# A change to a kernel

A Trainium2 kernel in raw Bass. Each change is traced through the code before it is run; then its result is given, and at the end why.

## The inputs

From the reference program:

~~~python
D_MODEL = 1024
BATCH = 1
SEQ = 256
DEPTH = 1
SSD_INNER = D_MODEL
SSD_HEAD_DIM = 64
SSD_HEADS = SSD_INNER // SSD_HEAD_DIM
SSD_GROUPS = 4
SSD_STATE = 128
SSD_CHUNK = 128
SSD_CONV = 4
SSD_BC = SSD_GROUPS * SSD_STATE
SSD_CONV_CH = SSD_INNER + 2 * SSD_BC
DT_MIN = 0.001
DT_MAX = 0.1
ATT_HEAD_DIM = 64
ATT_HEADS = D_MODEL // 128
ATT_INNER = ATT_HEADS * ATT_HEAD_DIM
Q_BLOCK = 128
N_GROUPS = 4
EXPERTS_PER_GROUP = 4
N_EXPERTS = N_GROUPS * EXPERTS_PER_GROUP
TOP_K = 2
EXPERT_FF = D_MODEL // 2
IN_SIZES = (SSD_INNER, SSD_CONV_CH, SSD_HEADS, ATT_INNER, ATT_INNER, ATT_INNER, ATT_HEADS, D_MODEL, D_MODEL)
N_IN = sum(IN_SIZES)
N_MOD = 6
DEEPNORM_ALPHA = (2 * DEPTH) ** 0.25
DEEPNORM_BETA = (8 * DEPTH) ** -0.25
LN_EPS = 1e-5
DEPTH_2 = 2
HEAD_DIM = 64
ROPE_THETA = 10000.0
NORM_EPS = 1e-6
QUERY_BLOCK = 128
N_MEM = 256
SWA_HEADS = 8
SWA_KV_HEADS = 2
SWA_WINDOW = 128
NSA_HEADS = 8
NSA_KV_GROUPS = 2
NSA_CMP_BLOCK = 32
NSA_CMP_STRIDE = 16
NSA_SEL_BLOCK = 64
def setup_inputs(seed=0):
    out = dict(first_inputs(seed))
    for name, value in second_inputs(seed + 1).items():
        if name != "x":
            out[name + "_2"] = value
    return out
def setup_inputs(seed=0):
    import zlib
    import numpy as np
    out = dict(_drawn_inputs(seed))
    spreads = {}
    factors = {'b_mod': 3.553,
     'conv_b': 5.441,
     'd_skip': 3.688,
     'ssd_norm_w': 4.55,
     'b_router_group': 6.046,
     'b_router_expert': 8.0,
     'swa_sinks_2': 3.651,
     'nsa_pe_k_2': 8.0,
     'mla_q_norm_2': 3.851,
     'norm_xattn_2': 3.464}
    for name, (base, spread) in spreads.items():
        noise = np.random.default_rng([zlib.crc32(name.encode()), seed]).standard_normal(out[name].shape)
        drawn = base * np.exp(spread * noise) if base else spread * noise
        out[name] = jnp.asarray(drawn.astype(out[name].dtype))
    for name, factor in factors.items():
        out[name] = (out[name] * factor).astype(out[name].dtype)
    return out
~~~

## The kernel

This version passes the check below. Parts that the changes do not touch are left out, as marked.

~~~python
from contextlib import ExitStack
import numpy as np
import concourse.bass as bass
from concourse import mybir
F32 = mybir.dt.float32
F32R = mybir.dt.float32r
I32 = mybir.dt.int32
ALU = mybir.AluOpType
ACT = mybir.ActivationFunctionType
AX_X = mybir.AxisListType.X
P = 128
SEQ = 256
TB = SEQ // P
D = 1024
KD = D // P
HALF = 512
# ... lines 17 to 19 left out
SSD_HEADS, SSD_P, SSD_GROUPS, SSD_N = 16, 64, 4, 128
SSD_R = SSD_HEADS // SSD_GROUPS
CONV_TILES = (D + 2 * SSD_GROUPS * SSD_N) // P
CONV_K = 4
FOX_HEADS = 8
# ... lines 25 to 36 left out
HEADS, HD = 8, 64
# ... lines 38 to 40 left out
MLA_Q, MLA_KV, MLA_QK, MLA_ROPE = 384, 256, 96, 32
XH, XD = 4, 128
# ... lines 43 to 54 left out
    def __init__(self, ap, full, free, given=0):
        self.ap, self.full, self.free, self.given = ap, full, free, given
        self.start, self.per, self.uses, self.total = {}, {}, {}, given
    def begin(self, part, per_round):
        self.part, self.start[part], self.per[part], self.uses[part] = part, self.total, per_round, []
# ... lines 60 to 68 left out
    def nth(self, part, name, rnd=0):
        return self.start[part] + rnd * self.per[part] + self.uses[part].index(name) + 1
class Steps:
    def __init__(self, eng, sem):
        self.eng, self.sem, self.base, self.n, self.rnd, self.per = eng, sem, 0, 0, 0, 0
    def begin(self, rnd, per):
        self.n, self.rnd, self.per = 0, rnd, per
    def done(self, ins):
        ins.then_inc(self.sem, 1)
        self.n += 1
    def settle(self):
        self.eng.wait_ge(self.sem, self.base + self.rnd * self.per + self.n)
# ... lines 81 to 84 left out
class Named:
    def __init__(self, sem, **parts):
        self.sem, self.parts, self.start, total = sem, {}, {}, 0
        for part, (rounds, names) in parts.items():
            self.parts[part], self.start[part] = names, total
            total += rounds * len(names)
        self.total = total
    def at(self, part, name, rnd=0):
        names = self.parts[part]
# ... lines 94 to 101 stand in the diff
LAYER_CHUNKS = ([f"in{i}" for i in IN_ORDER] + ["g0", "qb", "kvb", "g1", "g2", "cmp", "g3", "g4", "g5"]
                + ["bra", "brb", "brc", "memk", "out0", "out1", "memv", "xq", "xo"]
                + [f"gu{i}" for i in range(KFF // 2)] + [f"fd{i}" for i in range(6)])
# ... lines 105 to 113 left out
FILLERS = {("fox", 0, 0): ("gs0", 0), ("fox", 0, 1): ("gs0", 1)}
# ... lines 115 to 118 left out
    done = sum(GATE_PARTS_AT[:n])
# ... lines 120 to 142 left out
    place, at, landed = {}, 0, [0] * SLOTS
    for part, (rounds, names) in PARTS.items():
# ... lines 145 to 158 left out
def two_blocks(nc, t, out):
    with ExitStack() as ctx, nc.allow_non_contiguous_dma(reason="small vectors turned onto partitions"):
        def sb(name, shape, dt=F32):
            return ctx.enter_context(nc.sbuf_tensor(name, shape, dt))
        def sem(name):
            return ctx.enter_context(nc.semaphore(name))
# ... lines 165 to 168 left out
        h_rows = sb("h_rows", [P, TB, D])
        h_t_at = -(-nc.sbuf_base // 32) * 32
        h_t = sb("h_t", [P, KD, SEQ])
        ident = sb("ident", [P, P])
        tri = sb("tri", [P, SEQ])
# ... lines 174 to 184 left out
        stage = sb("stage", [P, P])
        c_col = sb("c_col", [P, KD])
        c_act = sb("c_act", [P, KD])
        conv_col = sb("conv_col", [P, CONV_TILES * (CONV_K + 1) + KD])
        bias24 = sb("bias24", [P, SSD_HEADS + FOX_HEADS])
        a_log_b = sb("a_log_b", [P, SSD_HEADS])
        d_skip_b = sb("d_skip_b", [P, SSD_HEADS])
        sp = sb("sp", [P, 6, TB, SSD_HEADS + FOX_HEADS])
        dt_a = sb("dt_a", [P, 5, TB, SSD_HEADS])
# ... lines 194 to 202 left out
        bn = sb("bn", [P, TB, 2, 6])
        mean_var = sb("mean_var", [P, TB, 2])
        square_sum = sb("square_sum", [P, TB])
# ... lines 206 to 211 stand in the diff
        sink_neg = sb("sink_neg", [P, HEADS])
        sink_e = sb("sink_e", [P, 4, HEADS])
        branch_g = sb("branch_g", [P, TB, HEADS * 3])
# ... lines 215 to 223 left out
        first_low = nc.alloc_sbuf_tensor_at("first_low", [P, KD, SEQ], F32R, offset=h_rows_at)
# ... lines 225 to 235 left out
        at = 0
        mod = view(at, 6, D)
        xs = view(at, TB, SSD_HEADS, SSD_P)
        at += 6 * D
        b_mod = view(at, 1, 2 * D)
# ... lines 241 to 257 left out
        BIAS_ROW = P - (len(MOD_CHUNKS) - len(MOD_FIRST)) * (HALF // P)
# ... lines 259 to 285 left out
        at = 0
# ... lines 287 to 323 left out
        at = S_AT + 3072
# ... lines 325 to 337 left out
        high_w.update({name: first_places[i % 2] for i, name in enumerate(FIRST_SPLIT)})
        first_high = view_r("first_high", 6 * D + CONV_TILES * SEQ, KD, SEQ)
# ... lines 340 to 348 left out
            ap = ctx.enter_context(nc.psum_tensor(f"ps_{name}", [P, n * HALF], F32))
            return Bank(ap, sem(f"{name}_full"), sem(f"{name}_free"))
        G0, G1 = bank("g0", 0, 1), bank("g1", 1, 1)
# ... lines 352 to 367 stand in the diff
        landed = [sem(f"landed{s}") for s in range(SLOTS)]
        in_x, in_small, in_ln, in_stage, in_route = (sem(n) for n in ("in_x", "in_small", "in_ln", "in_stage", "in_route"))
        in_c, in_vec = sem("in_c"), sem("in_vec")
        consts = sem("consts")
        stored = sem("stored")
        c_tanh, c_ready = sem("c_tanh"), sem("c_ready")
        sp_exp, sp_ln, sp_abs, sp_one = sem("sp_exp"), sem("sp_ln"), sem("sp_abs"), sem("sp_one")
        conv_done, conv_tanhed = sem("conv_done"), sem("conv_tanhed")
        angle_ready, sines_ready = sem("angle_ready"), sem("sines_ready")
        sums_exp, forget_ready = sem("sums_exp"), sem("forget_ready")
        seg_exp, seg_cut, decay_ready = sem("seg_exp"), sem("seg_cut"), sem("decay_ready")
        conv_ready, xdt_ready = sem("conv_ready"), sem("xdt_ready")
        route_in, route_out = sem("route_in"), sem("route_out")
# ... lines 381 to 387 stand in the diff
        expert_landed = [sem(f"expert_landed_{name}") for name in PAIR_CHUNKS]
        pick_ready, pick_g_ready = sem("pick_ready"), sem("pick_g_ready")
# ... lines 390 to 392 left out
        x_ready = Named(sem("x_ready"), mid=(1, ["x"]), layer=(LAYERS, ["ffn"]))
        squares = Named(sem("squares"), first=(1, ["gy"]), layer=(LAYERS, norms), last=(1, ["out"]))
# ... lines 395 to 401 stand in the diff
        in_layer, in_mem = sem("in_layer"), sem("in_mem")
        mod_parts = sem("mod_parts")
# ... lines 404 to 406 left out
        dve_steps, act_steps, pool_steps = sem("vector_steps"), sem("scalar_steps"), sem("gpsimd_steps")
        used = {}
        def chunk(eng, part, name, rnd=0):
            slot, count, per = PLACE[part, name]
            eng.wait_ge(landed[slot], count + rnd * per)
            return ring[:, slot, :]
        def keys(w, k, n):
            return w[:, 0:k * n].rearrange("p (k n) -> p k n", n=n)
        block = ctx.enter_context(nc.Block())
        @block.tensor
        def _(pe):
            def claim(b, name, rnd=0):
                v = b.turn(name, rnd)
                if not (isinstance(v, int) and v == 0):
                    pe.wait_ge(b.free, v)
# ... lines 422 to 428 left out
            def turned(part, tag, n, rnd=0):
                for r in range(max(0, n - 2), n):
                    b = (X, O)[r % 2]
                    pe.wait_ge(b.free, b.nth(part, f"{tag}{r}", rnd))
            def turn_rows(tag, pieces, rnd=0, size=P, ready={}):
                for r in range(0, len(pieces), 2):
                    if r // 2 in ready:
                        pe.wait_ge(*ready[r // 2])
                    b = (X, O)[r // 2 % 2]
                    claim(b, f"{tag}{r // 2}", rnd)
                    for i, piece in enumerate(pieces[r:r + 2]):
                        for tb in range(TB):
                            ins = pe.transpose(b.ap[0:size, i * SEQ + tb * P:i * SEQ + (tb + 1) * P], piece(tb), ident[:, :])
                    ins.then_inc(b.full, 1)
# ... lines 443 to 451 left out
            def product_rows(part, name, tag, lhs, w, nk, lo, n, rnd=0, last=True, blocks=range(TB)):
                for tb in blocks:
                    b = banks_of(part, tag)[tb]
                    claim(b, tag, rnd)
                    both = passes(lhs, w)
                    for k in range(nk):
                        for i, (x, a) in enumerate(both):
                            ins = pe.matmul(b.ap[:, 0:n], x[:, k, tb * P:(tb + 1) * P], a[:, k, lo:lo + n],
                                            start=k == 0 and i == 0, stop=k == nk - 1 and i == len(both) - 1)
                    ins.then_inc(b.full, 1)
                if last:
                    used[part, name] = (b, tag)
# ... lines 464 to 501 left out
            def turn_probs(part, step, rnd=0):
# ... lines 503 to 510 left out
                ins.then_inc(PT.full, 1)
            def output_step(part, step, v, rnd=0, width=HD):
                tag, kbs = step_tag(step), keys_of(step) // P
                claim(O, tag, rnd)
                pe.wait_ge(PT.free, PT.nth(part, tag, rnd))
# ... lines 516 to 519 left out
                ins.then_inc(O.full, 1)
# ... lines 521 to 532 left out
            pe.wait_ge(c_ready, 1)
            def modulation(i):
                name, b = MOD_CHUNKS[i], mod_bank(i)
                if i in MOD_SUMMED:
                    pe.wait_ge(mod_parts, MOD_SUMMED.index(i) + 1)
                    claim(b, name)
                    pe.matmul(b.ap[:, 0:HALF], tri[:, P:SEQ], mod_cols(i), start=True, stop=False)
                    used["first", name] = (mod_parts, lambda rnd: MOD_SUMMED.index(i) + 1)
                else:
                    w = keys(chunk(pe, "first", name), KD, HALF)
                    claim(b, name)
# ... lines 544 to 577 stand in the diff
            for b in G:
                pe.wait_ge(b.free, b.nth("first", "v"))
            pe.wait_ge(forget_ready, 1)
            attention("first", FOX_STEPS, q_t, lambda s: k_t, lambda s, i, b: v_rows[
                :, b, (2 * (2 * s[1] + i % 2) + i // 2) * HD:(2 * (2 * s[1] + i % 2) + i // 2 + 1) * HD], filler=lambda half: gate_half(*half))
            pe.wait_ge(O.free, O.nth("first", step_tag(FOX_STEPS[-1])))
            turn_rows("fox", [lambda tb, k=k: fox_o[:, tb, k * P:(k + 1) * P] for k in range(KF)])
            turned("first", "fox", 2)
            product_wide("first", "att", fox_ot)
            claim(X, "sums")
            a_in = dt_a[:, 1, :, :].rearrange("p t h -> p (t h)")
            pe.matmul(X.ap[:, 0:32], tri[:, 0:P], a_in, start=True, stop=True)
            pe.matmul(X.ap[:, 32:64], tri[:, P:SEQ], a_in, start=True, stop=True).then_inc(X.full, 1)
# ... lines 591 to 594 left out
            ins.then_inc(O.full, 1)
# ... lines 596 to 619 left out
            pe.wait_ge(O.free, O.nth("first", "b_rows"))
# ... lines 621 to 627 left out
            for c in range(TB):
# ... lines 629 to 635 left out
                ins.then_inc(PT.full, 1)
# ... lines 637 to 642 left out
            pe.wait_ge(rows.sem, rows.at("first", "gy"))
# ... lines 644 to 649 left out
            pe.wait_ge(rows.sem, rows.at("first", "mg"))
# ... lines 651 to 657 left out
            pe.wait_ge(rows.sem, rows.at("first", "h2"))
# ... lines 659 to 754 left out
                pe.wait_ge(rows.sem, rows.at("layer", "mix", l))
# ... lines 756 to 763 left out
                pe.wait_ge(rows.sem, rows.at("layer", "lat", l))
# ... lines 765 to 775 left out
                pe.wait_ge(rows.sem, rows.at("layer", "twice", l))
                turn_rows("nsc", [pair(kc_twice, 0, i) for i in range(4)], l)
                pe.wait_ge(rows.sem, rows.at("layer", "swa", l))
# ... lines 779 to 811 left out
                    pe.wait_ge(probs.sem, probs.at("layer", step_tag(step), l))
# ... lines 813 to 827 left out
                pe.wait_ge(rows.sem, rows.at("layer", "nsa", l))
# ... lines 829 to 840 left out
                        pe.wait_ge(rows.sem, rows.at("layer", "mk", l))
# ... lines 842 to 849 left out
                        pe.wait_ge(rows.sem, rows.at("layer", "blk", l))
# ... lines 851 to 857 left out
                        pe.wait_ge(rows.sem, rows.at("layer", "hcv", l))
# ... lines 859 to 868 left out
                        pe.wait_ge(rows.sem, rows.at("layer", "ob", l))
# ... lines 870 to 874 left out
                        pe.wait_ge(rows.sem, rows.at("layer", "mem", l))
# ... lines 876 to 879 left out
                pe.wait_ge(rows.sem, rows.at("layer", "merged", l))
# ... lines 881 to 885 left out
                pe.wait_ge(rows.sem, rows.at("layer", "xattn", l))
# ... lines 887 to 896 left out
                pe.wait_ge(rows.sem, rows.at("layer", "ffn", l))
# ... lines 898 to 922 left out
        def _(sync):
            last = [None] * SLOTS
            def sources(part, name, rnd):
                def cols(w, lo, n):
# ... lines 927 to 992 left out
            def load_pair(p, q, first=False):
                for j, name in enumerate(PAIR_CHUNKS):
# ... lines 995 to 998 left out
                    sync.dma_start(keys(pair_w[j], w.shape[1], w.shape[2]), w).then_inc(expert_landed[j], 16)
# ... lines 1000 to 1017 left out
            sync.dma_start(out[0].rearrange("(b p) n -> p b n", p=P), h_rows[:, :, :]).then_inc(stored, 16)
            sync.wait_ge(stored, 16)
        @block.gpsimd
        def _(pool):
            st = Steps(pool, pool_steps)
            st.done(pool.memset(ident[:, :], 0.0))
            st.done(pool.memset(tri[:, :], 1.0))
            st.done(pool.memset(causal[:, :], 0.0))
            st.done(pool.memset(cmp_mask[:, :, :], 0.0))
# ... lines 1027 to 1032 stand in the diff
            for i in range(PER_GROUP):
                st.done(pool.memset(back[:, i:i + 1], float(PER_GROUP - i)))
            st.done(pool.affine_select(out=ident[:, :], in_=ident[:, :], compare_op=ALU.not_equal, fill=1.0, base=0,
                                       pattern=[[-1, P]], channel_multiplier=1))
            st.done(pool.affine_select(out=tri[:, :], in_=tri[:, :], compare_op=ALU.is_ge, fill=0.0, base=0,
# ... lines 1038 to 1050 left out
            pool.sem_inc(consts, 1)
# ... lines 1052 to 1068 left out
        def _(act):
            st = Steps(act, act_steps)
            act.wait_ge(in_c, 16)
            act.activation(c_act[:, :], c_col[:, :], ACT.Tanh, scale=0.5).then_inc(c_tanh, 1)
            act.dma_start(stage[0:64, :], t["conv_w"][0].rearrange("j (t p) -> (j t) p", p=P)).then_inc(in_stage, 16)
            act.dma_start(stage[64:80, :], t["conv_b"][0].rearrange("(t p) -> t p", p=P)).then_inc(in_stage, 16)
            act.dma_start(stage[80:88, :], t["ssd_norm_w"][0].rearrange("(t p) -> t p", p=P)).then_inc(in_stage, 16)
            act.dma_start(stage[BIAS_ROW:, :], t["b_mod"][0, 2 * D:].rearrange("(t p) -> t p", p=P)).then_inc(in_stage, 16)
            act.dma_start(b_mod[0:1, :, :].rearrange("p a n -> p (a n)"), t["b_mod"][:, 0:2 * D]).then_inc(in_small, 16)
            act.dma_start(x_rows[:, :, :], t["x"][0].rearrange("(b p) n -> p b n", p=P)).then_inc(in_x, 16)
            for dst, src in ((bias24[:, 0:SSD_HEADS], "dt_bias"), (bias24[:, SSD_HEADS:], "forget_b"), (a_log_b[:, :], "a_log"),
                             (d_skip_b[:, :], "d_skip"), (route_b[:, 0:N_GROUPS], "b_router_group"), (route_b[:, N_GROUPS:], "b_router_expert")):
                act.dma_start(dst, t[src].broadcast_to([P, dst.shape[1]])).then_inc(in_vec, 16)
            act.dma_start(pos_i[:, :], t["positions_2"].rearrange("a (b p) -> p (a b)", p=P)).then_inc(in_vec, 16)
            act.dma_start(route_w[:, :, 0:N_GROUPS], t["w_router_group"][0].rearrange("(k p) n -> p k n", p=P)).then_inc(in_route, 16)
            act.dma_start(route_w[:, :, N_GROUPS:], t["w_router_expert"][0].rearrange("(k p) n -> p k n", p=P)).then_inc(in_route, 16)
            def copy_turned(part, tag, n, dst, rnd=0, size=P):
                for r in range(n):
# ... lines 1087 to 1089 left out
                    act.activation(d, b.ap[0:size, 0:d.shape[1] * SEQ].rearrange("p (k n) -> p k n", n=SEQ), ACT.Copy).then_inc(b.free, 1)
            def take(part, name, dst, func=ACT.Copy, scale=1.0, rnd=0):
                for i, b in enumerate(banks_of(part, name)):
# ... lines 1093 to 1097 left out
                    act.activation(d, src, func, scale=scale).then_inc(b.free, 1)
# ... lines 1099 to 1101 left out
            def make_high(name, rnd, *free, part="layer"):
                slot, count, per = PLACE[part, name]
                act.wait_ge(landed[slot], count + rnd * per)
                for where, value in free:
                    act.wait_ge(where, value)
                n = chunk_size(name)
                act.activation(high_w[name][:, 0:n], ring[:, slot, 0:n], ACT.Copy).then_inc(high_ready.sem, 1)
# ... lines 1109 to 1119 left out
            def exp_step(part, step, rnd=0):
# ... lines 1121 to 1125 left out
                for i in range(4):
                    s = scores[:, n % 2, i, 0:nk]
                    ins = act.activation(s, s, ACT.Exp, bias=neg_max[:, n % 2, i:i + 1], scale=-1.0, accum_out=den[:, n % 4, i:i + 1])
                ins.then_inc(probs.sem, 1)
            def attention(part, steps, rnd=0, filler=None, between={}):
                exp_step(part, steps[0], rnd)
                for n, step in enumerate(steps):
# ... lines 1133 to 1136 left out
                    kb = keys_of(step) // P
                    act.wait_ge(PT.full, PT.nth(part, step_tag(step), rnd))
                    act.activation(probs_t[:, :, 0:kb, :], PT.ap[:, :].rearrange("p (i b n) -> p i b n", i=4, b=2)[:, :, 0:kb, :], ACT.Copy)\
# ... lines 1140 to 1161 stand in the diff
                    make_high(FIRST_SPLIT[FIRST_SPLIT.index(name) + 2], 0, part="first")
            for i in range(4):
# ... lines 1164 to 1169 stand in the diff
            take_first("v", lambda j: v_rows[:, j, :])
            for i in range(2):
                for tb, b in enumerate(G):
                    act.wait_ge(b.full, b.nth("first", f"z{i}"))
                    act.activation(z_silu[:, tb, i * HALF:(i + 1) * HALF], b.ap[:, :], ACT.Tanh, scale=0.5).then_inc(z_tanhed, 1)
                make_high(f"ga{i}", 0, part="first")
# ... lines 1176 to 1179 left out
            def take_gate_half(name, tb):
                b, i = G[tb], int(name[2:])
                act.wait_ge(b.full, b.nth("first", name))
                act.activation(gate_ssd[:, tb, i * HALF:(i + 1) * HALF], b.ap[:, :], ACT.Tanh, scale=0.5).then_inc(b.free, 1)
# ... lines 1184 to 1187 left out
            act.activation(dt_a[:, 4], dt_a[:, 4], ACT.Exp).then_inc(sums_exp, 1)
            act.wait_ge(O.full, O.nth("first", "b_rows"))
            act.activation(b_rows[:, :, :], O.ap[:, :].rearrange("p (g n) -> p g n", n=SSD_N), ACT.Copy).then_inc(O.free, 1)
            for i in range(TB * SSD_GROUPS):
                act.wait_ge(seg_cut, i + 1)
                act.activation(decay[:, i], decay[:, i], ACT.Exp).then_inc(seg_exp, 1)
            take_gate_half("gs1", 0)
            act.wait_ge(S.full, S.nth("first", "states"))
            act.activation(states[:, :, :], S.ap[:, :].rearrange("p (g n) -> p g n", n=SSD_R * SSD_P), ACT.Copy).then_inc(S.free, 1)
# ... lines 1197 to 1200 left out
            for i, name in enumerate(["ln1_g", "ln1_b", "ln2_g", "ln2_b"]):
                act.dma_start(ln_rows[:, i, :], t[name].broadcast_to([P, D])).then_inc(in_ln, 16)
            for i in (6, 7):
                b = mod_bank(i)
                act.wait_ge(b.full, b.nth("first", MOD_CHUNKS[i]))
                act.activation(mod_cols(i), b.ap[:, :], ACT.Copy).then_inc(b.free, 1)
            copy_turned("first", "h2", 4, lambda r: h_t[:, 2 * r:2 * r + 2, :])
            act.wait_ge(route_in, 1)
            act.activation(rt_s[:, 1], rt_s[:, 0], ACT.Exp).then_inc(route_out, 1)
            act.wait_ge(route_in, 2)
            act.activation(rt_s[:, 12, :, 1:2], rt_s[:, 12, :, 0:1], ACT.Exp).then_inc(route_out, 1)
            def take_tokens(at_q):
                for j, b in enumerate((MO, MX)):
                    act.wait_ge(b.full, at_q)
                    act.activation(taken_t[:, 4 * j:4 * j + 4, :], b.ap[:, :].rearrange("p (k n) -> p k n", n=P), ACT.Copy).then_inc(b.free, 1)
# ... lines 1216 to 1218 left out
            with act.Fori(0, n_pairs) as q:
                act.wait_ge(M0.full, M0.nth("moe", "gate", q))
                act.activation(expert_t[:, 0, :], M0.ap[:, :], ACT.Tanh, scale=0.5).then_inc(expert_tanhed, 1)
                act.wait_ge(M1.full, M1.nth("moe", "turned", q))
                act.activation(pick_t[:, 0, :], M1.ap[:, 0:SEQ], ACT.Copy).then_inc(M1.free, 1)
                take_tokens(MO.nth("moe", "taken", q))
                for half, b in enumerate((MO, MX)):
                    act.wait_ge(b.full, b.nth("moe", "out", q))
                    act.activation(pair_y[:, 0, half * HALF:(half + 1) * HALF], b.ap[:, :], ACT.Copy).then_inc(b.free, 1)
            for l in range(LAYERS):
                for lo, name, n in ((G_MIX, "norm_mix_2", KD), (G_XATTN, "norm_xattn_2", KD), (G_MEM, "norm_mem_2", KD), (G_FFN, "norm_ffn_2", KD),
                                    (G_QN, "mla_q_norm_2", 3), (G_KVN, "mla_kv_norm_2", 2)):
                    act.dma_start(stage[lo:lo + n, :], t[name][l].rearrange("(t p) -> t p", p=P)).then_inc(in_layer, 16)
                for lo, name in ((G_PEK, "nsa_pe_k_2"), (G_PEV, "nsa_pe_v_2")):
                    act.dma_start(stage[lo:lo + 16, :], t[name][l].rearrange("(j a) d -> j (a d)", a=2)).then_inc(in_layer, 16)
                act.dma_start(sink_neg[:, :], t["swa_sinks_2"][l].rearrange("(a n) -> a n", a=1).broadcast_to([P, HEADS])).then_inc(in_layer, 16)
                act.dma_start(w2[:, 0, :], t["nsa_wk2_2"][l]).then_inc(in_layer, 16)
                act.dma_start(w2[:, 1, :], t["nsa_wv2_2"][l]).then_inc(in_layer, 16)
                def done(tag):
                    b = banks_of("layer", tag)[1]
                    return b.full, b.nth("layer", tag, l)
                make_high("in1", l, (last_used, l + 1))
                act.wait_ge(x_ready.sem, x_ready.start["layer"] + l)
# ... lines 1242 to 1252 left out
                act.wait_ge(var_ready.sem, var_ready.at("layer", "qn", l))
# ... lines 1254 to 1276 left out
                    act.wait_ge(masked.sem, masked.at("layer", step_tag(step), l))
# ... lines 1278 to 1348 left out
        def _(dve):
# ... lines 1350 to 1352 left out
            def across(v, n):
                return v.unsqueeze(1).broadcast_to([v.shape[0], n, v.shape[1]])
# ... lines 1355 to 1364 left out
                        dve.wait_ge(x_high.sem, x_high.at("layer", f"{tag}{k // 2}", rnd))
# ... lines 1366 to 1375 left out
            def make_low(name, part="layer", rnd=0):
                n, slot = chunk_size(name), PLACE[part, name][0]
                dve.wait_ge(high_ready.sem, high_ready.at(part, name, rnd))
                dve.tensor_tensor(ring_r[:, slot, 0:n], ring[:, slot, 0:n], high_w[name][:, 0:n].bitcast(F32), ALU.subtract).then_inc(low_ready.sem, 1)
# ... lines 1380 to 1400 left out
            def scale_shift(v, scale, shift):
                st.done(dve.tensor_tensor(v, v, across(scale, TB), ALU.mult))
                st.settle()
                return dve.tensor_tensor(v, v, across(shift, TB), ALU.add)
            def mask_step(part, step, rnd=0):
# ... lines 1406 to 1408 left out
                scale = {"mla": MLA_QK, "x": XD}.get(kind, HD) ** -0.5
# ... lines 1410 to 1430 left out
            def finish_step(part, step, dst, rnd=0, gate=None, width=HD, first=False):
# ... lines 1432 to 1444 left out
                dve.wait_ge(O.full, O.nth(part, tag, rnd))
                o4 = O.ap[:, 0:4 * width].rearrange("p (i d) -> p i d", d=width)
                if gate is None or first:
# ... lines 1448 to 1452 left out
                    dve.tensor_tensor(dst, o4, w, ALU.mult).then_inc(O.free, 1)
                    return None
                dve.tensor_tensor(o_tmp[:, :, :], o4, over(inv, width), ALU.mult).then_inc(O.free, 1)
                dve.wait_ge(O.free, O.nth(part, tag, rnd))
# ... lines 1457 to 1477 left out
            dve.tensor_scalar(c_act[:, :], c_act[:, :], 0.5, None, ALU.mult).then_inc(c_ready, 1)
            def add_modulation(i):
                slot, count, _ = PLACE["first", MOD_CHUNKS[i]]
                w, total = keys(ring[:, slot, :], KD, HALF), mod_cols(i)
                dve.wait_ge(landed[slot], count)
                for k in range(KD):
                    if k == 0:
                        ins = dve.tensor_scalar(total, w[:, k, :], c_act[:, k:k + 1], None, ALU.mult)
                    else:
                        ins = dve.scalar_tensor_tensor(total, w[:, k, :], c_act[:, k:k + 1], total, ALU.mult, ALU.add)
                    if k < KD - 1:
                        st.done(ins)
                        st.settle()
                ins.then_inc(mod_parts, 1)
            def take_modulation(i):
                b = mod_bank(i)
# ... lines 1494 to 1554 stand in the diff
                    dve.wait_ge(b.free, b.nth("first", f"xbc{c}"))
                for j in range(CONV_K):
                    for tile in range(4 * c, 4 * c + 4):
# ... lines 1558 to 1569 left out
            def conv_gate(c):
                dve.wait_ge(conv_tanhed, c + 1)
                u = conv[:, 4 * c:4 * c + 4, :]
# ... lines 1573 to 1578 stand in the diff
            convolve(2)
            make_low("k", "first")
            make_low("v", "first")
            convolve(3)
            make_low("z0", "first")
            conv_gate(0)
            conv_gate(1)
            make_low("z1", "first")
            conv_gate(2)
            conv_gate(3)
            for i in range(2):
                for tb, b in enumerate(G):
# ... lines 1591 to 1628 left out
            for half in range(2):
                for tb, b in enumerate(G):
                    d = gate_att[:, tb, half * HALF:(half + 1) * HALF]
                    dve.wait_ge(b.full, b.nth("first", f"att{half}"))
# ... lines 1633 to 1636 left out
            dve.tensor_tensor(dt_a[:, 4], X.ap[:, 32:64].rearrange("p (t h) -> p t h", t=TB), dt_a[:, 2], ALU.subtract).then_inc(X.free, 1)
            for r in range(4):
# ... lines 1639 to 1644 left out
                dve.tensor_tensor(xdt[:, tb, hs, :], src, over(dt_a[:, 0, tb, hs], SSD_P), ALU.mult).then_inc(b.free, 1)
# ... lines 1646 to 1675 left out
            rms_rows("first", "gy", D, LN_EPS, lambda tb: ssd_y[:, tb, :], lambda tb: ssd_y[:, tb, :]).then_inc(rows.sem, 1)
# ... lines 1677 to 1679 left out
            for i in range(2):
                for tb, b in enumerate(G):
                    cols = slice(i * HALF, (i + 1) * HALF)
# ... lines 1683 to 1696 left out
            for i in range(2):
                for tb, b in enumerate(G):
                    cols = slice(i * HALF, (i + 1) * HALF)
# ... lines 1700 to 1824 left out
            for l in range(LAYERS):
# ... lines 1826 to 1833 left out
                rms_rows("layer", "mix", D, RMS_EPS, lambda tb: x_rows[:, tb, :], lambda tb: h_rows[:, tb, :], l).then_inc(rows.sem, 1)
# ... lines 1835 to 1868 left out
                dve.wait_ge(rows.sem, rows.at("layer", "swa", l))
# ... lines 1870 to 1877 left out
                rms_rows("layer", "kvn", MLA_KV, RMS_EPS, lambda tb: proj[:, tb, C_KV:C_KR], lambda tb: lat[:, tb, MLA_Q:], l).then_inc(rows.sem, 1)
# ... lines 1879 to 1885 left out
                dve.wait_ge(rows.sem, rows.at("layer", "nsa", l))
# ... lines 1887 to 1900 left out
                def make_blocks():
# ... lines 1902 to 1904 left out
                    for v in range(2):
                        for half in range(2):
                            lanes = slice(HD * half, HD * half + HD)
# ... lines 1908 to 1944 left out
                    dve.wait_ge(probs.sem, probs.at("layer", step_tag(step), l))
# ... lines 1946 to 2021 left out
                        rms_rows("layer", "mem", D, RMS_EPS, lambda tb: mem_rows[:, tb, :], lambda tb: mem_rows[:, tb, :], l).then_inc(rows.sem, 1)
# ... lines 2023 to 2036 left out
                rms_rows("layer", "xattn", D, RMS_EPS, lambda tb: x_rows[:, tb, :], lambda tb: h_rows[:, tb, :], l).then_inc(rows.sem, 1)
# ... lines 2038 to 2048 left out
                rms_rows("layer", "ffn", D, RMS_EPS, lambda tb: x_rows[:, tb, :], lambda tb: h_rows[:, tb, :], l).then_inc(rows.sem, 1)
# ... lines 2050 to 2106 left out
~~~

## The check

Each version is built for the chip and then run in the instruction-level simulator with its race detector on. The run must end, and the outputs must be finite and agree with the reference within bounds. A version can fail by a data race, a semaphore race, a deadlock, NaN or inf, wrong values, a read of memory that it has not written, or a refusal by the build. The simulator fills memory that was never written with NaN and refuses most reads of bytes that still belong to an earlier tile. The race detector takes semaphore waits and drains, with what follows from them, as order. Queue order serves between TensorE's matmuls and transposes, except in the row-tile case below; on another engine it does not order a compute instruction's write after an earlier compute instruction's read, whatever the distance. It also counts as data races, when nothing orders them, two engines on one PSUM bank and 32-partition quadrant, reads included; two matmuls from different row tiles of one tiling mode into one bank and quadrant; and two Pool instructions in which different Q7 cores both read or both write the same 16 partitions, the cores being counted from each operand's start partition. A wait on an engine's compute instruction covers its earlier compute instructions. Most reads of SBUF or PSUM bytes last written under another tensor's name are refused, padding included.

## Change 1, to the kernel above

~~~diff
--- before.py
+++ after.py
@@ -94,8 +94,8 @@
         return self.start[part] + rnd * len(names) + names.index(name) + 1
 MOD_CHUNKS = [f"mod{i}" for i in range(6 * D // HALF)]
 MOD_FIRST = [MOD_CHUNKS[i] for i in (0, 2, 1, 3)]
-MOD_SUMMED = [0, 2, 8, 9, 10, 11]
-FIRST_CHUNKS = (MOD_FIRST + ["dtf"] + [f"xbc{i}" for i in range(4)] + ["q", "k", "v", "z0", "z1", "ga0", "ga1", "mod8", "gs0", "mod9", "att", "gs1",
+MOD_SUMMED = [8, 9, 10, 11]
+FIRST_CHUNKS = (MOD_FIRST[:2] + ["xbc0"] + MOD_FIRST[2:] + ["dtf"] + [f"xbc{i}" for i in range(1, 4)] + ["q", "k", "v", "z0", "z1", "ga0", "ga1", "mod8", "gs0", "mod9", "att", "gs1",
                 "mod4", "so0", "so1", "mod10", "mod5", "o0", "o1", "mod11", "mod6", "mod7"])
 PAIR_CHUNKS = ["gate0", "gate1", "up0", "up1", "down0", "down1"]
 GATE_CHUNKS = [f"g{i}" for i in range(6)]
@@ -206,6 +206,8 @@
         var_in = sb("var_in", [P, TB])
         rstd = sb("rstd", [P, TB])
         g_col = sb("g_col", [P, G_END])
+        mod_col = sb("mod_col", [P, 2, KD])
+        quarter = sb("quarter", [P, 1])
         neg_max = sb("neg_max", [P, 2, HEADS])
         den = sb("den", [P, 4, HEADS])
         rden = sb("rden", [P, 2, HEADS])
@@ -352,16 +354,15 @@
         S, PT = bank("s", 2, 2), bank("p", 4, 2)
         O, X = bank("o", 6, 1), bank("x", 7, 1)
         G, BANKS = (G0, G1), {"G0": G0, "G1": G1, "S": S, "P": PT, "O": O, "X": X}
-        ASIDE = ("bra1", "brb1", "brc1", "out1", "memv", "xo1")
-        MOD_ORDER = range(len(MOD_FIRST))
+        ASIDE = ("dtf", "bra1", "brb1", "brc1", "out1", "memv", "xo1")
         def mod_bank(i):
             if i in MOD_SUMMED:
                 return (S, PT)[MOD_SUMMED.index(i) % 2]
-            return G[i // 2 if i < len(MOD_FIRST) else i % 2]
+            return G[i % 2]
         def mod_cols(i):
             return mod[:, i // 2, i % 2 * HALF:(i % 2 + 1) * HALF]
         def banks_of(part, tag):
-            return (S, PT) if part == "layer" and tag in ASIDE else G
+            return (S, PT) if tag in ASIDE else G
         M0, M1, MO, MX = (Bank(b.ap, sem(f"expert_{n}_full"), sem(f"expert_{n}_free"), given)
                           for n, b, given in (("g0", G0, 2), ("g1", G1, 2), ("o", O, 1), ("x", X, 1)))
         EXPERT_BANKS = (M0, M1, MO, MX)
@@ -381,7 +382,7 @@
         high_ready = Named(sem("high_ready"), first=(1, FIRST_SPLIT), layer=(LAYERS, SPLIT))
         low_ready = Named(sem("low_ready"), first=(1, FIRST_SPLIT), layer=(LAYERS, SPLIT))
         x_high = Named(sem("x_high"), layer=(LAYERS, SPLIT_X))
-        first_low_ready = sem("first_low_ready")
+        first_low_ready, first_high_ready = sem("first_low_ready"), sem("first_high_ready")
         ff_high_ready, ff_low_ready = sem("ff_high_ready"), sem("ff_low_ready")
         gate_tanhed, ff_used = sem("gate_tanhed"), sem("ff_used")
         picked_ready, rounds_ready, sums_cleared = sem("picked_ready"), sem("rounds_ready"), sem("sums_cleared")
@@ -395,7 +396,7 @@
         var_ready = Named(sem("var_ready"), first=(1, ["h", "gy", "ln1", "h2"]), mid=(1, ["ln2"]), layer=(LAYERS, norms), last=(1, ["out"]))
         rstd_ready = Named(sem("rstd_ready"), first=(1, ["h", "gy", "ln1", "h2"]), mid=(1, ["ln2"]), layer=(LAYERS, norms), last=(1, ["out"]))
         gy_ready = sem("gy_ready")
-        rows = Named(sem("rows_ready"), first=(1, ["h_left", "h_right", "gy", "mg", "h2"]),
+        rows = Named(sem("rows_ready"), first=(1, ["h", "gy", "mg", "h2"]),
                      layer=(LAYERS, ["mix", "swa", "nsa", "twice", "lat", "mk", "blk", "hcv", "ob", "mem", "merged", "xattn", "ffn"]))
         masked = Named(sem("scores_masked"), first=(1, [step_tag(s) for s in FOX_STEPS]), layer=(LAYERS, [step_tag(s) for s in LAYER_STEPS]))
         probs = Named(sem("probs_ready"), first=(1, [step_tag(s) for s in FOX_STEPS]), layer=(LAYERS, [step_tag(s) for s in LAYER_STEPS]))
@@ -544,34 +545,66 @@
                     for k in range(KD):
                         pe.matmul(b.ap[:, 0:HALF], c_act[:, k:k + 1].broadcast_to([P, P]), w[:, k, :], start=k == 0, stop=False)
                     used["first", name] = (b, name)
-                if i == MOD_ORDER[0]:
-                    pe.wait_ge(in_small, 16)
-                    pe.wait_ge(in_stage, 16 * 4)
-                if i < len(MOD_FIRST):
-                    ins = pe.matmul(b.ap[:, 0:HALF], tri[0:1, P:SEQ], b_mod[0:1, 0, i * HALF:(i + 1) * HALF], start=False, stop=True)
-                else:
-                    for j in range(HALF // P):
-                        row = BIAS_ROW + (i - len(MOD_FIRST)) * (HALF // P) + j
-                        ins = pe.matmul(b.ap[:, j * P:(j + 1) * P], ident[BIAS_ROW:, row:row + 1].broadcast_to([P - BIAS_ROW, P]), stage[BIAS_ROW:, :],
-                                        start=False, stop=j == HALF // P - 1)
+                for j in range(HALF // P):
+                    row = BIAS_ROW + (i - len(MOD_FIRST)) * (HALF // P) + j
+                    ins = pe.matmul(b.ap[:, j * P:(j + 1) * P], ident[BIAS_ROW:, row:row + 1].broadcast_to([P - BIAS_ROW, P]), stage[BIAS_ROW:, :],
+                                    start=False, stop=j == HALF // P - 1)
                 ins.then_inc(b.full, 1)
-            for i in MOD_ORDER:
-                modulation(i)
+            def mod_quarters(j):
+                name, b = MOD_FIRST[j], G[j % 2]
+                w = keys(chunk(pe, "first", name), KD, HALF)
+                claim(b, name)
+                for k in range(KD):
+                    lanes = slice(32 * (k % 4), 32 * (k % 4) + 32)
+                    ins = pe.matmul(b.ap[lanes, :], c_act[:, k:k + 1].broadcast_to([P, 32]), w[:, k, :], start=k < 4, stop=k >= 4)
+                ins.then_inc(b.full, 1)
+                used["first", name] = (b, name)
+            def mod_columns(j):
+                b, (at_b, name) = G[j % 2], ((X, "mod_left") if j < 2 else (O, "mod_right"))
+                i = int(MOD_FIRST[j][3:])
+                pe.wait_ge(b.free, b.nth("first", MOD_FIRST[j]))
+                if j % 2 == 0:
+                    claim(at_b, name)
+                for k in range(4):
+                    col = at_b.ap[:, 4 * (j % 2) + k:4 * (j % 2) + k + 1]
+                    pe.matmul(col, mod_cols(i)[:, k * P:(k + 1) * P], quarter[:, :], start=True, stop=False)
+                    ins = pe.matmul(col, b_mod[0:1, 0, i * HALF + k * P:i * HALF + (k + 1) * P], tri[0:1, P:P + 1], start=False, stop=True)
+                if j % 2:
+                    ins.then_inc(at_b.full, 1)
+            mod_quarters(0)
+            pe.wait_ge(rows.sem, rows.at("first", "h"))
+            for r, b in enumerate((S, PT)):
+                claim(b, f"h{r}")
+                for k in range(4):
+                    for tb in range(TB):
+                        ins = pe.transpose(b.ap[:, k * SEQ + tb * P:k * SEQ + (tb + 1) * P], h_rows[:, tb, (4 * r + k) * P:(4 * r + k + 1) * P], ident[:, :])
+                ins.then_inc(b.full, 1)
+            mod_quarters(1)
+            pe.wait_ge(in_small, 16)
+            mod_columns(0)
+            mod_columns(1)
+            pe.wait_ge(in_stage, 16 * 4)
+            mod_quarters(2)
+            mod_columns(2)
+            mod_quarters(3)
+            mod_columns(3)
             claim(X, "conv_col")
             n = CONV_TILES * (CONV_K + 1) + KD
             pe.transpose(X.ap[:, 0:n], stage[0:n, :], ident[0:n, 0:n]).then_inc(X.full, 1)
-            turn_rows("h", [lambda tb, k=k: h_rows[:, tb, k * P:(k + 1) * P] for k in range(KD)],
-                      ready={0: (rows.sem, rows.at("first", "h_left")), 2: (rows.sem, rows.at("first", "h_right"))})
-            turned("first", "h", 4)
-            w = chunk(pe, "first", "dtf")[:, 0:KD * 24].rearrange("p (k n) -> p k n", n=24)
-            product_rows("first", "dtf", "dtf", h_t, w, KD, 0, 24)
-            pe.wait_ge(first_low_ready, 1)
+            def dt_forget():
+                for b in (S, PT):
+                    pe.wait_ge(b.free, b.nth("first", "h0" if b is S else "h1"))
+                w = chunk(pe, "first", "dtf")[:, 0:KD * 24].rearrange("p (k n) -> p k n", n=24)
+                product_rows("first", "dtf", "dtf", h_t, w, KD, 0, 24)
+            pe.wait_ge(first_low_ready, 2)
             for name in FIRST_SPLIT:
                 w, x = weights("first", name, KD, HALF), (first_high, first_low)
                 if name in ("v", "z0", "z1", "ga0", "ga1"):
                     product_rows("first", name, name, x, w, KD, 0, HALF)
                 else:
                     product_turned("first", name, name, x, w, KD)
+                if name == "xbc1":
+                    dt_forget()
             modulation(8)
             def gate_half(name, tb):
                 product_rows("first", name, name, h_t, keys(chunk(pe, "first", name), KD, HALF), KD, 0, HALF, last=tb == 1, blocks=(tb,))
@@ -1027,6 +1060,10 @@
             st.done(pool.memset(head_of[:, :], 1.0))
             st.done(pool.memset(half_power[:, :], -0.5))
             st.done(pool.memset(xbc_pad[:, :, 0:CONV_K - 1], 0.0))
+            st.done(pool.memset(quarter[:, :], 0.0))
+            st.settle()
+            for j in range(4):
+                st.done(pool.memset(quarter[32 * j:32 * j + 1, :], 1.0))
             st.settle()
             for i in range(HD // 2):
                 st.done(pool.memset(inv_freq[:, i:i + 1], float(np.float32(10000.0) ** np.float32(-i / (HD // 2)))))
@@ -1140,22 +1177,25 @@
                         .then_inc(PT.free, 1)
                     if n in between:
                         between[n]()
+            def keep_quarters(j):
+                b = G[j % 2]
+                act.wait_ge(b.full, b.nth("first", MOD_FIRST[j]))
+                act.activation(mod_cols(int(MOD_FIRST[j][3:])), b.ap[:, :], ACT.Copy).then_inc(b.free, 1)
+            def first_rows_high(r):
+                b = (S, PT)[r]
+                act.wait_ge(b.free, b.nth("first", f"h{r}"))
+                act.activation(first_high[:, 4 * r:4 * r + 4, :], h_t[:, 4 * r:4 * r + 4, :], ACT.Copy).then_inc(first_high_ready, 1)
+            keep_quarters(0)
+            keep_quarters(1)
             make_high("xbc0", 0, part="first")
-            for r in range(4):
-                b = (X, O)[r % 2]
-                act.wait_ge(b.full, b.nth("first", f"h{r}"))
-                for dst in (h_t, first_high):
-                    ins = act.activation(dst[:, 2 * r:2 * r + 2, :], b.ap[:, :].rearrange("p (k n) -> p k n", n=SEQ), ACT.Copy)
-                ins.then_inc(b.free, 1)
-            make_high("xbc1", 0, (rows.sem, rows.at("first", "h_right")), part="first")
+            first_rows_high(0)
+            keep_quarters(2)
+            keep_quarters(3)
+            first_rows_high(1)
+            make_high("xbc1", 0, (O.full, O.nth("first", "mod_right")), part="first")
             def conv_gate(c):
                 act.wait_ge(conv_done, c + 1)
                 act.activation(conv_tanh[:, 4 * c:4 * c + 4, :], conv[:, 4 * c:4 * c + 4, :], ACT.Tanh).then_inc(conv_tanhed, 1)
-            act.wait_ge(sp_abs, 1)
-            act.activation(a_log_b[:, :], a_log_b[:, :], ACT.Exp)
-            act.activation(sp[:, 1], sp[:, 1], ACT.Exp, scale=-1.0).then_inc(sp_exp, 1)
-            act.wait_ge(sp_one, 1)
-            act.activation(sp[:, 3], sp[:, 2], ACT.Ln).then_inc(sp_ln, 1)
             def take_first(name, *how):
                 take("first", name, *how)
                 if FIRST_SPLIT.index(name) + 2 < len(FIRST_SPLIT):
@@ -1164,6 +1204,12 @@
                 take_first(f"xbc{i}", lambda j, i=i: xbc_pad[:, 4 * i + 2 * j:4 * i + 2 * j + 2, CONV_K - 1:])
                 if i:
                     conv_gate(i - 1)
+                if i == 2:
+                    act.wait_ge(sp_abs, 1)
+                    act.activation(a_log_b[:, :], a_log_b[:, :], ACT.Exp)
+                    act.activation(sp[:, 1], sp[:, 1], ACT.Exp, scale=-1.0).then_inc(sp_exp, 1)
+                    act.wait_ge(sp_one, 1)
+                    act.activation(sp[:, 3], sp[:, 2], ACT.Ln).then_inc(sp_ln, 1)
             take_first("q", lambda j: q_t[:, 2 * j:2 * j + 2, :])
             take_first("k", lambda j: k_t[:, 2 * j:2 * j + 2, :])
             conv_gate(3)
@@ -1494,61 +1540,72 @@
                 dve.wait_ge(b.full, b.nth("first", MOD_CHUNKS[i]))
                 plus = 0.0 if i // 2 in (0, 3) else 1.0
                 dve.tensor_scalar(mod_cols(i), b.ap[:, 0:HALF], plus, None, ALU.add).then_inc(b.free, 1)
-            dve.wait_ge(c_ready, 1)
-            for i in MOD_SUMMED[:2]:
-                add_modulation(i)
             dve.wait_ge(in_x, 16)
             layer_norm("first", "h", x_rows, h_rows)
             layer_norm_end("first", "h", x_rows, h_rows)
-            for half, name in enumerate(("h_left", "h_right")):
-                cols = slice(half * HALF, (half + 1) * HALF)
-                for i in (half, 2 + half):
-                    take_modulation(i)
-                for i in (half, 2 + half):
-                    dve.wait_ge(mod_bank(i).free, mod_bank(i).nth("first", MOD_CHUNKS[i]))
-                scale_shift(h_rows[:, :, cols], mod[:, 1, cols], mod[:, 0, cols]).then_inc(rows.sem, 1)
+            dve.sem_inc(rows.sem, 1)
+            def first_columns(r):
+                at_b, name, b = ((X, "mod_left", S), (O, "mod_right", PT))[r]
+                dve.wait_ge(at_b.full, at_b.nth("first", name))
+                st.done(dve.tensor_copy(mod_col[:, 0, 4 * r:4 * r + 4], at_b.ap[:, 0:4]))
+                dve.tensor_scalar(mod_col[:, 1, 4 * r:4 * r + 4], at_b.ap[:, 4:8], 1.0, None, ALU.add).then_inc(at_b.free, 1)
+                st.settle()
+                dve.wait_ge(at_b.free, at_b.nth("first", name))
+                dve.wait_ge(b.full, b.nth("first", f"h{r}"))
+                for k in range(4 * r, 4 * r + 4):
+                    ins = dve.tensor_scalar(h_t[:, k, :], b.ap[:, (k - 4 * r) * SEQ:(k - 4 * r + 1) * SEQ], mod_col[:, 1, k:k + 1], mod_col[:, 0, k:k + 1],
+                                            ALU.mult, ALU.add)
+                ins.then_inc(b.free, 1)
+            def first_rows_low(r):
+                for b, i in ((S, 0), (PT, 1)):
+                    dve.wait_ge(b.full, b.nth("first", f"h{i}"))
+                dve.wait_ge(first_high_ready, r + 1)
+                dve.tensor_tensor(first_low[:, 4 * r:4 * r + 4, :], h_t[:, 4 * r:4 * r + 4, :], first_high[:, 4 * r:4 * r + 4, :].bitcast(F32), ALU.subtract)\
+                    .then_inc(first_low_ready, 1)
+            first_columns(0)
+            make_low("xbc0", "first")
+            first_rows_low(0)
+            first_columns(1)
+            first_rows_low(1)
             dve.wait_ge(X.full, X.nth("first", "conv_col"))
             nc_ = CONV_TILES * (CONV_K + 1)
             st.done(dve.tensor_scalar(conv_col[:, 0:nc_], X.ap[:, 0:nc_], 0.5, None, ALU.mult))
             dve.tensor_copy(conv_col[:, nc_:], X.ap[:, nc_:nc_ + KD]).then_inc(X.free, 1)
-            make_low("xbc0", "first")
-            for b, r in ((X, 2), (O, 3)):
-                dve.wait_ge(b.free, b.nth("first", f"h{r}"))
-            dve.tensor_tensor(first_low[:, :, :], h_t[:, :, :], first_high[:, :, :].bitcast(F32), ALU.subtract).then_inc(first_low_ready, 1)
-            dve.wait_ge(in_vec, 16 * 7)
-            for tb, b in enumerate(G):
-                dve.wait_ge(b.full, b.nth("first", "dtf"))
-                dve.tensor_tensor(sp[:, 0, tb, :], b.ap[:, 0:24], bias24[:, :], ALU.add).then_inc(b.free, 1)
-            for b in G:
-                dve.wait_ge(b.free, b.nth("first", "dtf"))
-            st.done(dve.tensor_scalar(sp[:, 0, :, SSD_HEADS:], sp[:, 0, :, SSD_HEADS:], -1.0, None, ALU.mult))
-            st.settle()
-            dve.scalar_tensor_tensor(sp[:, 1], sp[:, 0], -1.0, sp[:, 0], ALU.mult, ALU.max).then_inc(sp_abs, 1)
-            dve.wait_ge(sp_exp, 1)
-            dve.tensor_scalar(sp[:, 2], sp[:, 1], 1.0, None, ALU.add).then_inc(sp_one, 1)
-            dve.wait_ge(sp_one, 1)
-            st.done(dve.tensor_scalar(sp[:, 4], sp[:, 2], -1.0, None, ALU.add))
-            st.settle()
-            st.done(dve.tensor_scalar(sp[:, 5], sp[:, 4], 0.0, None, ALU.is_equal))
-            st.settle()
-            st.done(dve.tensor_tensor(sp[:, 4], sp[:, 4], sp[:, 5], ALU.add))
-            st.settle()
-            st.done(dve.reciprocal(sp[:, 4], sp[:, 4]))
-            st.done(dve.tensor_tensor(sp[:, 5], sp[:, 5], sp[:, 1], ALU.mult))
-            st.settle()
-            st.done(dve.tensor_tensor(sp[:, 4], sp[:, 4], sp[:, 1], ALU.mult))
-            st.settle()
-            dve.wait_ge(sp_ln, 1)
-            st.done(dve.tensor_tensor(sp[:, 3], sp[:, 3], sp[:, 4], ALU.mult))
-            st.settle()
-            st.done(dve.tensor_tensor(sp[:, 3], sp[:, 3], sp[:, 5], ALU.add))
-            st.settle()
-            st.done(dve.scalar_tensor_tensor(sp[:, 5], sp[:, 0], 0.0, sp[:, 3], ALU.max, ALU.add))
-            st.settle()
-            st.done(dve.tensor_copy(dt_a[:, 0], sp[:, 5, :, 0:SSD_HEADS]))
-            st.done(dve.tensor_scalar(sp[:, 5, :, SSD_HEADS:], sp[:, 5, :, SSD_HEADS:], HD ** 0.5, None, ALU.mult))
-            st.settle()
-            dve.scalar_tensor_tensor(dt_a[:, 1], dt_a[:, 0], -1.0, across(a_log_b[:, :], TB), ALU.mult, ALU.mult).then_inc(forget_ready, 1)
+            def take_dt_forget():
+                dve.wait_ge(in_vec, 16 * 7)
+                for tb, b in enumerate((S, PT)):
+                    dve.wait_ge(b.full, b.nth("first", "dtf"))
+                    dve.tensor_tensor(sp[:, 0, tb, :], b.ap[:, 0:24], bias24[:, :], ALU.add).then_inc(b.free, 1)
+                for b in (S, PT):
+                    dve.wait_ge(b.free, b.nth("first", "dtf"))
+                st.done(dve.tensor_scalar(sp[:, 0, :, SSD_HEADS:], sp[:, 0, :, SSD_HEADS:], -1.0, None, ALU.mult))
+                st.settle()
+                dve.scalar_tensor_tensor(sp[:, 1], sp[:, 0], -1.0, sp[:, 0], ALU.mult, ALU.max).then_inc(sp_abs, 1)
+                dve.wait_ge(sp_exp, 1)
+                dve.tensor_scalar(sp[:, 2], sp[:, 1], 1.0, None, ALU.add).then_inc(sp_one, 1)
+                dve.wait_ge(sp_one, 1)
+                st.done(dve.tensor_scalar(sp[:, 4], sp[:, 2], -1.0, None, ALU.add))
+                st.settle()
+                st.done(dve.tensor_scalar(sp[:, 5], sp[:, 4], 0.0, None, ALU.is_equal))
+                st.settle()
+                st.done(dve.tensor_tensor(sp[:, 4], sp[:, 4], sp[:, 5], ALU.add))
+                st.settle()
+                st.done(dve.reciprocal(sp[:, 4], sp[:, 4]))
+                st.done(dve.tensor_tensor(sp[:, 5], sp[:, 5], sp[:, 1], ALU.mult))
+                st.settle()
+                st.done(dve.tensor_tensor(sp[:, 4], sp[:, 4], sp[:, 1], ALU.mult))
+                st.settle()
+                dve.wait_ge(sp_ln, 1)
+                st.done(dve.tensor_tensor(sp[:, 3], sp[:, 3], sp[:, 4], ALU.mult))
+                st.settle()
+                st.done(dve.tensor_tensor(sp[:, 3], sp[:, 3], sp[:, 5], ALU.add))
+                st.settle()
+                st.done(dve.scalar_tensor_tensor(sp[:, 5], sp[:, 0], 0.0, sp[:, 3], ALU.max, ALU.add))
+                st.settle()
+                st.done(dve.tensor_copy(dt_a[:, 0], sp[:, 5, :, 0:SSD_HEADS]))
+                st.done(dve.tensor_scalar(sp[:, 5, :, SSD_HEADS:], sp[:, 5, :, SSD_HEADS:], HD ** 0.5, None, ALU.mult))
+                st.settle()
+                dve.scalar_tensor_tensor(dt_a[:, 1], dt_a[:, 0], -1.0, across(a_log_b[:, :], TB), ALU.mult, ALU.mult).then_inc(forget_ready, 1)
             make_low("xbc1", "first")
             def convolve(c):
                 for b in G:
@@ -1573,6 +1630,7 @@
                 dve.scalar_tensor_tensor(u, conv_tanh[:, 4 * c:4 * c + 4, :], 1.0, u, ALU.add, ALU.mult).then_inc(conv_ready, 1)
             make_low("xbc2", "first")
             convolve(0)
+            take_dt_forget()
             make_low("xbc3", "first")
             convolve(1)
             make_low("q", "first")
~~~

### Trace

1. The diff in order.
 - Chunk lists: `MOD_SUMMED` becomes [8, 9, 10, 11]. `FIRST_CHUNKS` becomes mod0, mod2, xbc0, mod1, mod3, dtf, xbc1 and so on.
 - SBUF: `mod_col` [P,2,8] and `quarter` [P,1] are added.
 - Banks: `mod_bank` loses the special case for the first four chunks, and "dtf" moves from G0/G1 to S/PT.
 - Semaphores: `first_high_ready` is new, and `rows` has "h" in place of "h_left" and "h_right".
 - TensorE: `mod_quarters`, `mod_columns`, transposes of raw h into S/PT, and `dt_forget` after xbc1.
 - Pool: memsets of `quarter`.
 - ScalarE: `keep_quarters`, `first_rows_high`, and the softplus Exp/Ln moved into the xbc loop at i == 2.
 - VectorE: `first_columns`, `first_rows_low`, and `take_dt_forget` between `convolve(0)` and `make_low("xbc3")`.

2. Chunk order. TensorE consumes mod0, mod2, mod1, mod3, xbc0, xbc1, dtf, xbc2. In the list xbc0 lies two places before mod3, and dtf one place before xbc1. The refill code and SLOTS are left out, so only a very small ring could turn this into a wait. `MOD_SUMMED.index(i) % 2` gives mod8 S, mod9 PT, mod10 S, mod11 PT, as the old indices 2 to 5 did. The `mod_parts` targets become 1 to 4, and the two early `add_modulation` calls that made increments 1 and 2 are removed with them. The counts agree.

3. Is `mod_quarters` sound? For k = 0 the output is partitions 0:32 with start True, for k = 3 it is 96:128 with start True, and for k = 4 it is 0:32 again with start False. The Trainium skill's PSUM page says that `first_mm` clears a bank only over the quadrants written, so the starts at k = 1, 2, 3 leave quadrant 0's bits alone. k = 4 to 7 each add to the matching quadrant. All use 128 contraction rows, so no two row tiles are involved.

4. Does `mod_columns` give the right vector? `quarter` is 1.0 at partitions 0, 32, 64, 96 and 0.0 elsewhere, so the product adds one row of each quadrant's partial sum. The second matmul adds the bias with `start=False`. Each next column's start clears bits only after the previous column is complete. j=0 is mod0, into X columns 0 to 3; j=1 is mod2, into 4 to 7; j=2 is mod1 and j=3 is mod3, in O. `first_columns` takes 0:4 as shift and 4:8 plus 1.0 as scale, then multiplies and adds in that order. The arithmetic holds.

5. Pool memsets of `quarter`. The zero memset uses core k on partitions 16k, while the ones use core 0 at 0, 32, 64, 96. Different cores thus write the same partitions. `st.settle()` stands between them and again after them, which orders both pairs.

6. Is the "h" signal tied to completed rows? `layer_norm_end(...)` is followed by `dve.sem_inc(rows.sem, 1)`, a separate increment. The PSUM page warns that an increment on a sequencer instruction does not signal completion of earlier engine work. Whether `layer_norm_end` ends with a settle is in left-out lines. Formerly the wait on `mod_bank(i).free` covered that work before `scale_shift`. This stays an open possibility of a race, not shown by printed lines.

7. Overlays. `first_low` lies on `h_rows`. `first_rows_low` waits for S.full "h0" and PT.full "h1", so every transpose has finished reading. It also waits for `first_high_ready` r+1, and ScalarE gave that after `b.free` for h{r}, so the `h_t` writes are ordered. `make_high("xbc1")` now waits for O.full "mod_right", which follows TensorE's last read of the four first chunks in `mod` and of `b_mod`.

8. Start-up waits, traced in turn.
 - ScalarE: keep 0, keep 1, high xbc0, then S.free "h0".
 - VectorE: X.full "mod_left" follows keep 1; it frees X and S, then runs `make_low("xbc0")` and low(0) after high(0).
 - ScalarE goes on to keep 2, keep 3; TensorE then fills O; VectorE's `first_columns(1)` frees O and PT; ScalarE does high(1) and high xbc1; VectorE does low(1).
 - TensorE needs X free for conv_col, which it is, and `first_low_ready` reaches 2. Start-up closes with no cycle.

9. The xbc loop on ScalarE after the change:
 - i=0: `take_first("xbc0")`, which also makes high xbc2.
 - i=1: `take_first("xbc1")`, high xbc3, then `conv_gate(0)`, waiting for `conv_done` >= 1.
 - i=2: `take_first("xbc2")`, high q, then `if i: conv_gate(i - 1)`, which is `conv_gate(1)`, with `act.wait_ge(conv_done, c + 1)`, i.e. 2. Only after that come `act.wait_ge(sp_abs, 1)` and the Exp with `.then_inc(sp_exp, 1)`.

10. VectorE over the same stretch: `make_low("xbc1")`, `make_low("xbc2")`, `convolve(0)`, `take_dt_forget()`, `make_low("xbc3")`, `convolve(1)`. `convolve(0)` brings `conv_done` to 1. In `take_dt_forget`, S/PT.full "dtf" arrive, since TensorE runs `dt_forget()` after xbc1 with S and PT free. VectorE gives `sp_abs` and reaches `dve.wait_ge(sp_exp, 1)`.

11. Can these two waits both be met? `sp_exp` needs ScalarE to pass `conv_done` >= 2. The second `conv_done` comes from `convolve(1)`, which VectorE issues only after `take_dt_forget` returns, so after `sp_exp` >= 1. Could one convolve increment twice? Its increment line is left out, yet the four calls `convolve(0)` to `convolve(3)` answer the targets 1, 2, 3, 4 in `conv_gate`, each of which guards the four tiles at `4 * c`; one increment per call is what fits. Another source of `sp_exp` would also break the cycle, but the only printed one is the moved line, and its old place before the loop is deleted. Formerly Exp preceded every `conv_gate`, so no such cycle existed.

12. Rest of the chain. TensorE can finish xbc2. xbc3 needs its low half from `make_low("xbc3")`, which also stands behind `take_dt_forget`, so TensorE stops there too. ScalarE is held by `conv_done` at 1 and VectorE by `sp_exp` at 0. No DMA or Pool instruction shown raises either.

13. Weighing. The cycle between `conv_gate(1)` on ScalarE and `dve.wait_ge(sp_exp, 1)` on VectorE occurs on every schedule. The possible race at `dve.sem_inc(rows.sem, 1)` rests on unseen lines and ranks below it. The forecast is a hang: the run should stop in the convolution stretch with ScalarE, VectorE and then TensorE waiting for ever.

Verdict before the run: it deadlocks (chance of passing: 3 in 100).

### Result

The version failed with a data race.

~~~text
RaceCondition: Single-core race (core 0)
READ(conv_col) without proper synchronization with prior op WRITE(conv_col) which is DVE instruction #27, but this READ is only synchronized with DVE instructions through #26.
Prior Instruction I-9912 : DVE TensorScalarPtr wait:S[x_full]>=2 out=[dt.float32@conv_col_set:[[88, 128], [1, 80]]] in=[dt.float32@ps_x_set:[[512, 128], [1, 80]], 0.5] op0=AluOpType.mult reverse0=False op1=AluOpType.bypass reverse1=False apply_transpose=False is_tensor_scalar_addr=False is_scalar_tensor_tensor=False is_tensor_tensor_scan=False negate_second_output=False  update:S[vector_steps]++1
Current Instruction I-9920 : DVE TensorScalarPtr wait:S[g1_free]>=3 out=[dt.float32@arena_set+6144:[[31100, 128], [1, 256]]] in=[dt.float32@arena_set+12288:[[31100, 128], [1, 256]], dt.float32@conv_col_set:[[88, 128], [1, 1]], dt.float32@conv_col_set+64:[[88, 128], [1, 1]]] op0=AluOpType.mult reverse0=False op1=AluOpType.add reverse1=False apply_transpose=False is_tensor_scalar_addr=False is_scalar_tensor_tensor=False is_tensor_tensor_scan=False negate_second_output=False  update:S[vector_steps]++1
~~~

## Trying a fix

VectorE #27 scales `conv_col` after `x_full` reaches 2, raising `vector_steps`; I-9920 in `convolve(0)` reads those columns as scalars. Its `g1_free` >= 3 follows `keep_quarters(1)`, `keep_quarters(3)` and the take of xbc0. The third needs TensorE past `first_low_ready` >= 2, so it likely covers `first_rows_low(1)`, #26, and nothing later. Formerly the softplus settles stood between write and reads; the change moved them into `take_dt_forget()`, behind `convolve(0)`. A wait on `vector_steps` is needed before the reads; one settle beside the write serves every convolve. Separately, steps 9 to 11 hold: `sp_exp` waits behind `conv_gate(1)`, whose `conv_done` waits behind `sp_exp`. The Exp and Ln must precede `conv_gate(1)`; running them at i == 1 does that.

~~~diff
--- before.py
+++ after.py
@@ -1205,5 +1205,5 @@
                 if i:
                     conv_gate(i - 1)
-                if i == 2:
+                if i == 1:
                     act.wait_ge(sp_abs, 1)
                     act.activation(a_log_b[:, :], a_log_b[:, :], ACT.Exp)
@@ -1572,4 +1572,5 @@
             st.done(dve.tensor_scalar(conv_col[:, 0:nc_], X.ap[:, 0:nc_], 0.5, None, ALU.mult))
             dve.tensor_copy(conv_col[:, nc_:], X.ap[:, nc_:nc_ + KD]).then_inc(X.free, 1)
+            st.settle()
             def take_dt_forget():
                 dve.wait_ge(in_vec, 16 * 7)
~~~

The settle counts the scaling write, so `convolve(0)` reads it in order. At i == 1 ScalarE needs only `conv_done` 1 and then `sp_abs`; VectorE has high xbc2, TensorE runs dtf without another G bank, and `sp_exp`, `sp_one`, `sp_ln` follow in turn. No increment is added, so counts and space stay. What remains is a race in left-out lines, or one further on that the first stop hid; that risk is moderate. Chance of passing: 80 in 100.

The patched version passed the check.

The pass confirms both hunks together; neither was tested alone, and the patched version was not run on a chip. The settle is a real wait, so the patch cures. "A wait on `vector_steps` is needed" is too narrow: `X.free` for conv_col would also serve, as the later `tensor_copy` raises it. The cost: ScalarE takes xbc2 only after the Exp and Ln; by the printed order, placing them above `conv_gate(i - 1)` at i == 2 would also break the cycle and avoid that, though it was not run.

## Why change 1 failed

By the check, order on VectorE comes from semaphore waits and drains, with what follows from them: `done` only increments, and of these two only `settle` waits. The softplus settles had protected the taps. For the cycle, a wait must not stand before the increment that its own release depends on.

The Trainium skill's VectorE page reports stale `[P,1]` scalars for consecutive operations, and that one intervening DVE operation removes it. Here `tensor_copy` and two `make_low` subtractions intervene, so by that measurement the race would not be expected to show on a chip, though a measurement is not a guarantee of order.

The trace in hindsight. Step 10 is true in what it lists but left out the deciding question. It listed "`make_low("xbc1")`, `make_low("xbc2")`, `convolve(0)`, `take_dt_forget()`" and checked only the counts that could block. No step asked which later reads the softplus block's settles had served. The settles printed between the `conv_col` write and the call of `convolve(0)` stand in the body of `take_dt_forget`, called later.

The cycle in steps 9 to 13 agrees with the printed order, and the patched version removes it with `if i == 1:`. No run shows the hang; the race in `convolve(0)` came earlier. Step 13 weighed the cycle against one possible race, at `dve.sem_inc(rows.sem, 1)`, and never looked for one in `convolve(0)`, which runs before the cycle closes. Its forecast that the run would end in a hang was wrong: the run stopped at the race.

Step 6's `dve.sem_inc(rows.sem, 1)` stays in the patched version and drew no complaint there, which settles nothing about the chip.

To carry over. When a block that holds waits is moved later on one engine, take each earlier access and each access to the same bytes between the old and new places, where either is a write, and name the wait or drain that now orders them, before looking for cycles further on.
